# A change to a kernel

A Trainium2 kernel in Tile. Each change is traced through the code before it is run; then its result is given, and at the end why.

## The reference

~~~python
import jax, jax.numpy as jnp
from jax import lax
import numpy as np
D_MODEL = 1024
BATCH = 1
SEQ = 1024
DEPTH = 1
HEAD_DIM = 128
HEADS_PER_GROUP = 4
DILATION_GROUPS = ((128, 1), (512, 4), (2048, 16))
N_GROUPS = 3
ATT_WIDTH = HEADS_PER_GROUP * HEAD_DIM
QKV_WIDTH = N_GROUPS * ATT_WIDTH
BAND_BLOCK = 128
LRU_WIDTH = D_MODEL
LRU_BLOCKS = 16
LRU_BLOCK_DIM = LRU_WIDTH // LRU_BLOCKS
CONV_WIDTH = 4
LRU_C = 8.0
N_BRANCHES = 2
NORM_EPS = 1e-6
NEG_INF = -1e30
SPLIT_SIZES = (QKV_WIDTH, QKV_WIDTH, QKV_WIDTH, ATT_WIDTH, LRU_WIDTH, LRU_WIDTH, N_BRANCHES * D_MODEL)
IN_WIDTH = 3 * QKV_WIDTH + ATT_WIDTH + 2 * LRU_WIDTH + N_BRANCHES * D_MODEL
kernel_name = "hybrid_dilated_attn_rglru_block"
def rms_norm(x, gain):
    xf = x.astype(jnp.float32)
    y = xf * lax.rsqrt(jnp.mean(xf * xf, axis=-1, keepdims=True) + NORM_EPS)
    return (y * gain.astype(jnp.float32)).astype(x.dtype)
def dilated_window_group(q, k, v, window, dilation):
    B, S, H, Dh = q.shape
    span = window // dilation
    L = S // dilation
    n_blk = -(-L // BAND_BLOCK)
    Lp = n_blk * BAND_BLOCK
    def to_sub(t):
        t = t.astype(jnp.float32).reshape(B, L, dilation, H, Dh).transpose(0, 2, 1, 3, 4)
        return jnp.pad(t, ((0, 0), (0, 0), (0, Lp - L), (0, 0), (0, 0)))
    def band(t):
        t = jnp.pad(to_sub(t), ((0, 0), (0, 0), (BAND_BLOCK, 0), (0, 0), (0, 0)))
        t = t.reshape(B, dilation, n_blk + 1, BAND_BLOCK, H, Dh)
        return jnp.concatenate([t[:, :, :-1], t[:, :, 1:]], axis=3)
    qs = to_sub(q).reshape(B, dilation, n_blk, BAND_BLOCK, H, Dh)
    kb = band(k)
    vb = band(v)
    s = jnp.einsum('brnqhd,brnkhd->brnhqk', qs, kb) * (Dh ** -0.5)
    qi = jnp.arange(BAND_BLOCK)[:, None] + BAND_BLOCK
    ki = jnp.arange(2 * BAND_BLOCK)[None, :]
    dist = qi - ki
    key_pos = jnp.arange(n_blk)[:, None, None] * BAND_BLOCK + ki[None] - BAND_BLOCK
    valid = (dist >= 0) & (dist <= span) & (key_pos >= 0)
    s = jnp.where(valid[None, None, :, None], s, NEG_INF)
    m = jnp.max(s, axis=-1)
    p = jnp.exp(s - m[..., None])
    l = jnp.sum(p, axis=-1)
    m = jnp.swapaxes(m, -1, -2)
    l = jnp.swapaxes(l, -1, -2)
    o = jnp.einsum('brnhqk,brnkhd->brnqhd', p, vb) / l[..., None]
    def from_sub(t):
        t = t.reshape((B, dilation, Lp) + t.shape[4:])[:, :, :L]
        t = jnp.swapaxes(t, 1, 2)
        return t.reshape((B, S) + t.shape[3:])
    return from_sub(o), from_sub(m), from_sub(l)
def dilated_attention(q, k, v):
    B, S, _ = q.shape
    shp = (B, S, N_GROUPS, HEADS_PER_GROUP, HEAD_DIM)
    qg, kg, vg = q.reshape(shp), k.reshape(shp), v.reshape(shp)
    outs, maxes, dens = [], [], []
    for g, (window, dilation) in enumerate(DILATION_GROUPS):
        o, m, l = dilated_window_group(qg[:, :, g], kg[:, :, g], vg[:, :, g], window, dilation)
        outs.append(o)
        maxes.append(m)
        dens.append(l)
    o = jnp.stack(outs, 0)
    m = jnp.stack(maxes, 0)
    l = jnp.stack(dens, 0)
    wgt = l * jnp.exp(m - jnp.max(m, axis=0, keepdims=True))
    o = jnp.sum(wgt[..., None] * o, axis=0) / jnp.sum(wgt, axis=0)[..., None]
    return o.reshape(B, S, ATT_WIDTH).astype(q.dtype)
def causal_depthwise_conv(u, w, b):
    S = u.shape[1]
    up = jnp.pad(u, ((0, 0), (CONV_WIDTH - 1, 0), (0, 0)))
    y = b
    for j in range(CONV_WIDTH):
        y = y + up[:, CONV_WIDTH - 1 - j: CONV_WIDTH - 1 - j + S] * w[j]
    return y
def rg_lru(u, w_rg, b_rg, w_ig, b_ig, lru_lambda):
    B, S, _ = u.shape
    uf = u.astype(jnp.float32)
    ub = uf.reshape(B, S, LRU_BLOCKS, LRU_BLOCK_DIM)
    r = jax.nn.sigmoid(jnp.einsum('bshi,hij->bshj', ub, w_rg.astype(jnp.float32)).reshape(B, S, LRU_WIDTH) + b_rg.astype(jnp.float32))
    i = jax.nn.sigmoid(jnp.einsum('bshi,hij->bshj', ub, w_ig.astype(jnp.float32)).reshape(B, S, LRU_WIDTH) + b_ig.astype(jnp.float32))
    log_a = -LRU_C * r * jax.nn.softplus(-lru_lambda.astype(jnp.float32))
    a = jnp.exp(log_a)
    xin = jnp.sqrt(-jnp.expm1(2.0 * log_a)) * (i * uf)
    def combine(left, right):
        a1, b1 = left
        a2, b2 = right
        return a1 * a2, a2 * b1 + b2
    _, h = lax.associative_scan(combine, (a, xin), axis=1)
    return h.astype(u.dtype)
def hybrid_layer(x, c, w_mod, b_mod, g_pre, w_in, conv_w, conv_b, w_rg, b_rg, w_ig, b_ig,
                 lru_lambda, w_pa, w_pb, w_o, g_post):
    mod = jax.nn.silu(c) @ w_mod + b_mod
    shift, scale, gate = jnp.split(mod[:, None, :], 3, axis=-1)
    h = rms_norm(x, g_pre) * (1 + scale) + shift
    proj = h @ w_in
    split_at = [int(v) for v in np.cumsum(SPLIT_SIZES)[:-1]]
    q, k, v, g_att, u, g_lru, merge = jnp.split(proj, split_at, axis=-1)
    y_a = (dilated_attention(q, k, v) * jax.nn.silu(g_att)) @ w_pa
    u = causal_depthwise_conv(u, conv_w, conv_b)
    y_b = (rg_lru(u, w_rg, b_rg, w_ig, b_ig, lru_lambda) * jax.nn.silu(g_lru)) @ w_pb
    gate_a, gate_b = jnp.split(jax.nn.sigmoid(merge), N_BRANCHES, axis=-1)
    out = (gate_a * y_a + gate_b * y_b) @ w_o
    return x + gate * rms_norm(out, g_post)
def setup_inputs(seed: int = 0) -> dict:
    key = jax.random.key(seed)
    ks = jax.random.split(key, 20)
    f32 = jnp.float32
    nrm = lambda k, shape, s: jax.random.normal(k, shape, f32) * s
    u = jax.random.uniform(ks[13], (DEPTH, LRU_WIDTH), f32, 0.9, 0.999)
    a_base = u ** (1.0 / LRU_C)
    lru_lambda = jnp.log(a_base) - jnp.log1p(-a_base)
    return {
        "x": nrm(ks[0], (BATCH, SEQ, D_MODEL), 1.0),
        "c": nrm(ks[1], (BATCH, D_MODEL), 1.0),
        "w_mod": nrm(ks[2], (DEPTH, D_MODEL, 3 * D_MODEL), 0.5 * D_MODEL ** -0.5),
        "b_mod": nrm(ks[3], (DEPTH, 3 * D_MODEL), 0.01),
        "g_pre": 1.0 + nrm(ks[4], (DEPTH, D_MODEL), 0.05),
        "w_in": nrm(ks[5], (DEPTH, D_MODEL, IN_WIDTH), D_MODEL ** -0.5),
        "conv_w": nrm(ks[6], (DEPTH, CONV_WIDTH, LRU_WIDTH), CONV_WIDTH ** -0.5),
        "conv_b": nrm(ks[7], (DEPTH, LRU_WIDTH), 0.01),
        "w_rg": nrm(ks[8], (DEPTH, LRU_BLOCKS, LRU_BLOCK_DIM, LRU_BLOCK_DIM), LRU_BLOCK_DIM ** -0.5),
        "b_rg": nrm(ks[9], (DEPTH, LRU_WIDTH), 0.01),
        "w_ig": nrm(ks[10], (DEPTH, LRU_BLOCKS, LRU_BLOCK_DIM, LRU_BLOCK_DIM), LRU_BLOCK_DIM ** -0.5),
        "b_ig": nrm(ks[11], (DEPTH, LRU_WIDTH), 0.01),
        "lru_lambda": lru_lambda,
        "w_pa": nrm(ks[14], (DEPTH, ATT_WIDTH, D_MODEL), ATT_WIDTH ** -0.5),
        "w_pb": nrm(ks[15], (DEPTH, LRU_WIDTH, D_MODEL), LRU_WIDTH ** -0.5),
        "w_o": nrm(ks[16], (DEPTH, D_MODEL, D_MODEL), D_MODEL ** -0.5),
        "g_post": 1.0 + nrm(ks[17], (DEPTH, D_MODEL), 0.05),
    }
def reference(x, c, w_mod, b_mod, g_pre, w_in, conv_w, conv_b, w_rg, b_rg, w_ig, b_ig,
              lru_lambda, w_pa, w_pb, w_o, g_post):
    for layer in range(DEPTH):
        x = hybrid_layer(x, c, w_mod[layer], b_mod[layer], g_pre[layer], w_in[layer],
                         conv_w[layer], conv_b[layer], w_rg[layer], b_rg[layer],
                         w_ig[layer], b_ig[layer], lru_lambda[layer], w_pa[layer],
                         w_pb[layer], w_o[layer], g_post[layer])
    return x
_drawn_inputs = setup_inputs
def setup_inputs(seed=0):
    import zlib
    import numpy as np
    out = dict(_drawn_inputs(seed))
    spreads = {}
    factors = {'b_mod': 4.248,
     'g_pre': 3.398,
     'conv_b': 6.839,
     'b_rg': 64.0,
     'b_ig': 58.432,
     'g_post': 4.083}
    for name, (base, spread) in spreads.items():
        noise = np.random.default_rng([zlib.crc32(name.encode()), seed]).standard_normal(out[name].shape)
        drawn = base * np.exp(spread * noise) if base else spread * noise
        out[name] = __import__('jax').numpy.asarray(drawn.astype(out[name].dtype))
    for name, factor in factors.items():
        out[name] = (out[name] * factor).astype(out[name].dtype)
    return out
~~~

## The kernel

This version passes the check below. Parts that the changes do not touch are left out, as marked.

~~~python
from contextlib import ExitStack
import concourse.bass as bass
import concourse.tile as tile
from concourse import mybir
from concourse._compat import with_exitstack
F32 = mybir.dt.float32
F32R = mybir.dt.float32r
AF = mybir.ActivationFunctionType
OP = mybir.AluOpType
PSUM = bass.MemoryType.PSUM
DRAM = bass.MemoryType.DRAM
P = 128
S = 1024
D = 1024
KC = D // P
NG = 3
NH = 4
HALF = 512
STRIDE = (1, 4, 8)
RSCALE = float(P) ** -0.5
EPS = 1e-6
NEG = -1e30
C_C, C_BMOD, C_GPRE, C_CW, C_CB, C_BR, C_BI, C_LAM, C_GPOST = 0, 8, 32, 40, 72, 80, 88, 96, 104
N_COLS = 112
K_ID, K_M01, K_M2 = 0, 128, 384
N_CONST = 512
NBIG = 33
NHALF = 24
AHEAD = 4
NW = AHEAD + 1
GM, GK = 2, 3
PAHEAD = 3
BANKS = {"pj": 3, "s": 1, "t": 2, "o": 2}
NSTART = 3
NWM = 5
NM, NS = 32, 64
WARM = (0, 0, 3, 3, 4, 4, 4, 5)
GORDER = (2, 0, 1)
@with_exitstack
def hybrid_kernel(ctx: ExitStack, tc: tile.TileContext, xT, x, cols, wmod, wmodg, wst, wb, wv, wg, wpa, wpb, wo, cst, out):
    nc = tc.nc
    V, A, T, G = nc.vector, nc.scalar, nc.tensor, nc.gpsimd
    const = ctx.enter_context(tc.tile_pool(name="const", bufs=1))
    big = ctx.enter_context(tc.tile_pool(name="big", bufs=NBIG))
    wp = ctx.enter_context(tc.tile_pool(name="wp", bufs=4))
    ps = ctx.enter_context(tc.tile_pool(name="ps", bufs=2, space=PSUM))
    dram = ctx.enter_context(tc.tile_pool(name="dram", bufs=2, space=DRAM))
    phase = ctx.enter_context(ExitStack())
    work = phase.enter_context(tc.tile_pool(name="wm", bufs=NWM))
    n_names = [0]
    def nm(s):
        n_names[0] += 1
        return f"{s}_{n_names[0]}"
    def bigt(s, dt=F32, shape=(P, S)):
        return big.tile(list(shape), dt, tag="big", name=nm(s))
    def pst(tag):
        return ps.tile([P, HALF], F32, tag=tag, name=nm(tag), bufs=BANKS[tag])
    def f(ap):
        return ap.bitcast(F32)
    def col(base, i):
        return cl[:, base + i:base + i + 1]
    def rawt(shape=(P, KC, P)):
        return wp.tile(list(shape), F32, tag="wraw", name=nm("wraw"))
    def wpair(shape=(P, 4, P)):
        return [wp.tile(list(shape), F32R, tag=tg, name=nm(tg), bufs=NW) for tg in ("whi", "wlo")]
    def do_split(hi, lo, raw):
        A.copy(hi, raw)
        V.tensor_sub(lo, raw, f(hi))
    def pool_split(hi, lo, raw, eng=A.copy):
        eng(hi, raw)
        G.tensor_sub(lo, raw, f(hi))
    def rsqrt_newton(v, n, pool, tag):
        r = pool.tile([P, n], F32, tag=tag + "r", name=nm(tag + "r"))
        s = pool.tile([P, n], F32, tag=tag + "s", name=nm(tag + "s"))
# ... lines 75 to 86 left out
    cl = const.tile([P, N_COLS], F32, name="cl")
    nc.sync.dma_start(cl, cols)
    wms, wsr = [], []
    def load_mod(kc, halves=(0, 1)):
        if 0 in halves:
            wms.append(work.tile([P, KC, 2 * P], F32, tag="wm", name=nm("wm")))
        for i in halves:
            nc.sync.dma_start(wms[kc][:, 4 * i:4 * i + 4], wmod[kc, :, 4 * i:4 * i + 4])
    def load_ws(kc):
        ws = rawt((P, NSTART * P))
        nc.sync.dma_start(ws, wst[kc])
        wsr.append(ws)
# ... lines 99 to 105 left out
    ident = const.tile([P, P], F32, name="ident")
    nc.sync.dma_start(ident, cst[:, K_ID:K_ID + P])
    masks = const.tile([P, N_CONST - P], F32, name="masks")
    ones = const.tile([P, 1], F32, name="ones")
    V.memset(ones, 1.0)
    def mcol(n):
        return mod[0][:, NM * n:NM * n + 1]
    def wide(c, n):
        return c.to_broadcast([P, n])
    sc = const.tile([P, KC], F32, name="sc")
    A.activation(sc, cl[:, C_C:C_C + KC], AF.Sigmoid)
    V.tensor_mul(sc, sc, cl[:, C_C:C_C + KC])
    bm1 = const.tile([P, KC], F32, name="bm1")
    V.tensor_scalar(bm1, cl[:, C_BMOD + KC:C_BMOD + 2 * KC], 1.0, None, op0=OP.add)
    one = const.tile([P, 1], F32, name="one")
    A.activation(one, ones, AF.Sqrt)
    scol = const.tile([P, KC], F32, name="scol")
    shcol = const.tile([P, KC], F32, name="shcol")
    acc_mod, hhi, hlo, wsp = {}, [], [], []
    mod = []
    NA, NV = 4, 6
    def mod_p(kc, ks, first=False, last=False):
        for k in ks:
            for i in range(2):
                n = 2 * kc + i
                T.matmul(mod[0][:, NM * n:NM * n + NM], lhsT=wms[kc][:, k, i * P:(i + 1) * P], rhs=wide(sc[:, k:k + 1], NM),
                         start=first and k == ks[0] and i == 0, stop=last and k == ks[-1], skip_group_check=True)
    def mod_a(kc):
        for k in range(NA):
            A.activation(wms[kc][:, k], wms[kc][:, k], AF.Copy, scale=sc[:, k:k + 1])
    def mod_g(kc):
        w = wms[kc]
        G.tensor_add(w[:, 0:2], w[:, 0:2], w[:, 2:4])
        G.tensor_add(w[:, 0], w[:, 0], w[:, 1])
    def mod_v(kc):
        w = wms[kc]
        for k in range(NA, NV):
            V.scalar_tensor_tensor(w[:, 0], w[:, k], sc[:, k:k + 1], w[:, 0], op0=OP.mult, op1=OP.add)
    def mod_t(kc):
        mod_p(kc, range(NV, KC), True)
        for i in range(2):
            n = 2 * kc + i
            T.matmul(mod[0][:, NM * n:NM * n + NM], lhsT=wms[kc][:, 0, i * P:(i + 1) * P], rhs=wide(ones, NM),
                     start=False, stop=True, skip_group_check=True)
    def mod_c(kc):
        V.tensor_scalar(shcol[:, kc:kc + 1], mcol(2 * kc), col(C_BMOD, kc), None, op0=OP.add)
        V.tensor_scalar(scol[:, kc:kc + 1], mcol(2 * kc + 1), bm1[:, kc:kc + 1], col(C_GPRE, kc),
                        op0=OP.add, op1=OP.mult)
    def split_ws(kc):
        ws = wsr[kc]
        whi, wlo = wpair((P, NSTART * P))
        A.copy(whi, ws)
        G.tensor_sub(wlo, ws, f(whi))
        wsp.append((whi, wlo))
    def h_x(kc):
        for th, r in enumerate(rsps if kc == 0 else (rsb, rsps[1])):
            x_ = xt[kc][:, HS[th]]
            V.scalar_tensor_tensor(x_, x_, scol[:, kc:kc + 1], r, op0=OP.mult, op1=OP.mult)
    def h_hi(kc, c=slice(0, S)):
        if len(hhi) == kc:
            hhi.append(bigt("hhi", F32R))
        A.activation(hhi[kc][:, c], xt[kc][:, c], AF.Identity, bias=shcol[:, kc:kc + 1])
    def h_lo(kc):
        hlo.append(bigt("hlo", F32R))
        V.scalar_tensor_tensor(hlo[kc], xt[kc], shcol[:, kc:kc + 1], f(hhi[kc]), op0=OP.add, op1=OP.subtract)
    def mm_start(kc, passes):
        whi, wlo = wsp[kc]
        for n in passes:
            w, h = (wlo if n == 1 else whi), (hlo if n == 2 else hhi)[kc]
            for i in range(NSTART):
                for th in range(2):
                    T.matmul(acc[i][th], lhsT=w[:, i * P:(i + 1) * P], rhs=h[:, th * HALF:(th + 1) * HALF],
                             start=(kc == 0 and n == 0), stop=(kc == KC - 1 and n == 2))
    HS = [slice(0, HALF), slice(HALF, S)]
# ... lines 180 to 195 left out
    def sums(sq, first):
        for tb in range(8):
            T.matmul(ssq[:, NS * tb:NS * tb + NS], lhsT=sq[:, tb * P:(tb + 1) * P], rhs=wide(ones, NS), start=(first and tb == 0),
                     stop=not first, skip_group_check=True)
    sums(sqs[0], True)
    sums(sqs[-1], False)
    var = const.tile([P, 8], F32, name="var")
# ... lines 203 to 210 left out
    for tb in range(8):
        T.transpose(rsps[tb // 4][:, tb % 4 * P:(tb % 4 + 1) * P], rs[:, tb:tb + 1].to_broadcast([P, P]), ident)
    rsb = work.tile([P, HALF], F32, tag="rsb", name="rsb", bufs=1)
# ... lines 214 to 247 left out
    z = const.tile([P, KC], F32, name="z")
    sp = const.tile([P, KC], F32, name="sp")
    q1 = const.tile([P, KC], F32, name="q1")
# ... lines 251 to 255 left out
    s2 = const.tile([P, KC], F32, name="s2")
# ... lines 257 to 266 left out
    spp = const.tile([P, KC], F32, name="spp")
    spn = const.tile([P, KC], F32, name="spn")
# ... lines 269 to 272 left out
    hp = ctx.enter_context(tc.tile_pool(name="half", bufs=NHALF))
    tiny = ctx.enter_context(tc.tile_pool(name="tiny", bufs=2))
    def ht(dt=F32, shape=(P, HALF)):
        return hp.tile(list(shape), dt, tag="half", name=nm("half"))
    def wblock(key):
        return wb[CB[key] - NSTART]
    def halves(ap, g, th):
        st = STRIDE[g]
        n = HALF // st
        if st == 1:
            return ap[:, HS[th]], lambda t: t
        return (ap.rearrange("p (r j) -> p r j", r=st)[:, :, th * n:(th + 1) * n],
                lambda t: t.rearrange("p (j r) -> p r j", r=st))
    def evac(dst, pss, g):
        for th in range(2):
            o, perm = halves(dst, g, th)
            (A.copy, V.tensor_copy)[th](o, perm(pss[th]))
    Vd = [[dram.tile([S, 2 * P], F32, tag="Vd", name=nm("Vd"), bufs=6) for _ in range(NG)] for _ in range(2)]
    Od = [[dram.tile([P, S], F32, tag="Od", name=nm("Od"), bufs=12) for _ in range(NG)] for _ in range(NH)]
    Sd = [dram.tile([P, S], F32, tag="Sd", name=nm("Sd"), bufs=4) for _ in range(NH)]
    Wd = [dram.tile([NG, S], F32, tag="Wd", name=nm("Wd"), bufs=4) for _ in range(NH)]
    def put_values(d, b, src):
        nc.sync.dma_start(d.rearrange("(b p) c -> p b c", p=P)[:, b:b + 2], src)
    def get_values(v, d, g, i, c):
        if g == 0:
            nc.sync.dma_start(v, d.rearrange("(b p) c -> p b c", p=P)[:, 4 * i:4 * i + 4, c])
        elif g == 2:
            nc.sync.dma_start(v, d.rearrange("(p r) c -> p r c", r=8)[:, 4 * i:4 * i + 4, c])
        else:
            src = d.rearrange("(h p r) c -> h p r c", h=2, r=4)
            to = v.rearrange("p (r h) c -> h p r c", h=2)
            for h in range(2):
                nc.sync.dma_start(to[h], src[h, :, 2 * i:2 * i + 2, c])
    class Plain:
        def __init__(self, pr, g):
            self.pr, self.g, self.ws = pr, g, []
        def load(self):
            self.raw = [rawt((P, 4, 2 * P)) for _ in range(2)]
            for i, raw in enumerate(self.raw):
                nc.sync.dma_start(raw, wv[self.g * 2 + self.pr, :, 4 * i:4 * i + 4])
        def split(self):
            for raw in self.raw:
                for k in (0, 2):
                    self.ws.append(wpair((P, 2, 2 * P)))
                    do_split(*self.ws[-1], raw[:, k:k + 2])
# ... lines 318 to 332 left out
        def __init__(self, head):
            self.head = head
        def load(self):
            self.raw = rawt()
            nc.sync.dma_start(self.raw, wblock(("k", self.head.g, self.head.j)))
        def split(self):
            self.w = bigt("khi", F32R, (P, KC, P)), bigt("klo", F32R, (P, KC, P))
            do_split(*self.w, self.raw)
        def step(self, n):
            th, half = divmod(n, 2)
            if half == 0:
                self.p = pst("pj")
            hi, lo = self.w
            for kc in range(4 * half, 4 * half + 4):
                mm3(T, self.p, hi[:, kc], lo[:, kc], hhi[kc][:, HS[th]], hlo[kc][:, HS[th]], kc == 0, kc == KC - 1)
            if half:
                o, perm = halves(self.head.tiles(1), self.head.g, th)
                (A.copy, V.tensor_copy)[th](o, perm(self.p))
    m01 = masks[:, :2 * P]
    m2 = masks[:, 2 * P:]
    sts = [const.tile([P, 48], F32, name=f"st{j}") for j in range(NH)]
    class Head:
        def __init__(self, j, g, q=None, k=None):
            self.j, self.g, self.q, self.k = j, g, q, k
            self.pg, self.pt = [None] * 4, [None] * 4
        def tiles(self, i):
            if i:
                self.k = self.k or bigt("k")
                return self.k
            self.q = self.q or bigt("q")
            return self.q
        def store(self, i, th, x_, p):
            o, perm = halves(self.tiles(i), self.g, th)
            V.tensor_add(o, perm(x_), perm(p))
        def load(self):
            pr, jj = divmod(self.j, 2)
            self.v = [ht(F32, (P, 4, P)) for _ in range(2)]
            for i, v in enumerate(self.v):
                get_values(v, Vd[pr][self.g], self.g, i, slice(jj * P, (jj + 1) * P))
        def keys(self, b):
            n = 2 if b % (8 // STRIDE[self.g]) else 1
            return n, b + 1 - n
# ... lines 375 to 389 left out
        def slots(self, gi):
            for b in (2 * gi, 2 * gi + 1):
                n, kb = self.keys(b)
                for s in range(n):
                    yield b, s, n, kb
        def turn(self, gi):
            tp = pst("t")
            pt = self.pt[gi] = ht()
            w = 0
            for b, s, _, _ in self.slots(gi):
                T.transpose(tp[:, w:w + P], self.pg[gi][:, b % 2, s * P:(s + 1) * P], ident)
                w += P
            (A.copy if gi % 2 else V.tensor_copy)(pt[:, :w], tp[:, :w])
        def values(self, gi):
            g = self.g
            if gi == 0:
                self.o = [pst("o") for _ in range(2)]
            for i, (b, s, n, kb) in enumerate(self.slots(gi)):
                r, h2 = divmod(b, 8 // STRIDE[g])
                if g == 1:
                    o = self.o[h2].rearrange("p (j r) -> p r j", r=4)[:, r]
                else:
                    o = self.o[b // 4][:, b % 4 * P:(b % 4 + 1) * P]
                T.matmul(o, lhsT=self.v[(kb + s) // 4][:, (kb + s) % 4], rhs=self.pt[gi][:, i * P:(i + 1) * P], start=(s == 0),
                         stop=(s == n - 1))
        def finish(self):
            ot = bigt("ot")
            for i, eng in enumerate((A.copy, V.tensor_copy)):
                if self.g == 2:
                    eng(ot.rearrange("p (j r) -> p r j", r=8)[:, 4 * i:4 * i + 4],
                        self.o[i].rearrange("p (r j) -> p r j", r=4))
                else:
                    eng(ot[:, HS[i]], self.o[i])
            nc.sync.dma_start(Od[self.j][self.g], ot)
        def steps(self):
            r = [[] for _ in range(7)]
            for gi in range(4):
                for st, fn in ((gi, self.scores), (gi + 1, self.turn), (gi + 2, self.values)):
                    r[st].append(lambda fn=fn, gi=gi: fn(gi))
            r[6].append(self.finish)
            if self.g == GORDER[-1]:
                r += weights(self.j)
            return r
    def weights(j):
        t = []
        def turn():
# ... lines 436 to 439 left out
            d1 = dram.tile([48, P], F32, tag="d1", name=nm("d1"))
# ... lines 441 to 450 left out
        def order():
# ... lines 452 to 460 left out
            M = t[4][:, 0]
# ... lines 462 to 464 left out
        def exp():
            A.activation(t[2], t[2], AF.Exp)
        def norm():
            al, lw, L = t[2], t[3], t[4][:, 1]
            V.tensor_mul(lw, lw, al)
            V.tensor_add(L, lw[:, 0], lw[:, 1])
            V.tensor_add(L, L, lw[:, 2])
            V.reciprocal(L, L)
            V.tensor_tensor(al, al, L[:, None, :].to_broadcast([8, 3, P]), op=OP.mult)
            nc.sync.dma_start(Wd[j].rearrange("g (c i) -> c g i", c=8), al)
        return [[turn], [], [], [], [order], [exp], [norm]]
    AT = []
# ... lines 477 to 479 left out
        def load(g):
            t[g] = ht(), ht()
            nc.sync.dma_start(t[g][0], Od[j][g][:, c])
            nc.sync.dma_start(t[g][1], Wd[j][g:g + 1, c].partition_broadcast(P))
        def add(g):
            o, w = t[g]
            V.tensor_mul(o, o, w)
            if g:
                V.tensor_add(t[0][0], t[0][0], o)
        def load_gate():
            t["sg"] = ht()
            nc.sync.dma_start(t["sg"], Sd[j][:, c])
        def gate():
            V.tensor_mul(t[0][0], t[0][0], t["sg"])
        def split():
            if th == 0:
                AT.append((bigt("ahi", F32R), bigt("alo", F32R)))
            o = t[0][0]
            hi, lo = AT[j]
            A.copy(hi[:, c], o)
            G.tensor_sub(lo[:, c], o, f(hi[:, c]))
# ... lines 501 to 505 left out
    PROD = {"M1": "B11", "M6": "T2", "M2": "B21", "M7": "T3", "M5": "T1", "M4": "T4", "M3": "B22"}
    class Pair:
        def __init__(self, src1, src2, Q, store, round_=None):
            self.src, self.Q, self.store, self.w = (src1, src2), Q, store, {}
            self.round = round_ or V.tensor_copy
        def load(self):
            self.raw = [rawt() for _ in range(2)]
            for r, x_ in zip(self.raw, self.src):
                nc.sync.dma_start(r, x_)
        def sums(self):
            a1, a2 = self.raw
            w4 = (P, 4, P)
            s3, s2 = ht(F32, w4), ht(F32, w4)
            G.tensor_sub(s3, a1[:, :4], a2[:, :4])
            G.tensor_add(a2[:, :4], a2[:, :4], a2[:, 4:])
            G.tensor_sub(s2, a2[:, :4], a1[:, :4])
            self.parts = {"M1": a1[:, :4], "M6": s2, "M2": a1[:, 4:], "M7": s3, "M5": a2[:, :4], "M4": a2[:, 4:],
                          "M3": a1[:, 4:]}
        def prep(self, m):
            hi, lo = self.w[m] = wpair()
            src = self.parts[m]
            self.round(hi, src)
            G.tensor_sub(lo, src, f(hi))
            if m == "M2":
                G.tensor_sub(src, src, self.parts["M6"])
        def product(self, m, o):
            hi, lo = self.w[m]
            ops = self.Q[PROD[m]]
            for a, (xh, xl) in enumerate(ops):
                mm3(T, o, hi[:, a], lo[:, a], xh, xl, a == 0, a == len(ops) - 1)
    ORDER = ("M1", "M6", "M2", "M7", "M5", "M4", "M3")
    ORDER0 = ("M1", "M2", "M3", "M6", "M7", "M5", "M4")
    def prep(pairs, k):
        n, st = divmod(k, 7)
        if n < len(pairs):
            pairs[n].prep(pairs[n].order[st])
    def begin(pairs, order0=False):
        for n, pr in enumerate(pairs):
            pr.order = ORDER0 if order0 and n == 0 else ORDER
        pairs[0].sums()
        for k in range(AHEAD):
            prep(pairs, k)
    def run_pairs(pairs, hooks, banks):
        for k in range(7 * len(pairs)):
            n, st = divmod(k, 7)
            pr = pairs[n]
            m = pr.order[st]
            if st == 0 and n + 1 < len(pairs):
                pairs[n + 1].load()
            if st == 2 and n + 1 < len(pairs):
                pairs[n + 1].sums()
            prep(pairs, k + AHEAD)
            o = pst(banks(k))
            pr.product(m, o)
            if m == "M1":
                m1 = ht()
                V.tensor_copy(m1, o)
            elif m == "M6":
                x_ = ht()
                V.tensor_add(x_, m1, o)
            elif m == "M2":
                pr.store(0, 0, m1, o)
            elif m == "M7":
                y_ = ht()
                V.tensor_add(y_, x_, o)
            elif m == "M5":
                V.tensor_add(x_, x_, o)
                pr.store(1, 1, y_, o)
                if pr.order is ORDER0:
                    pr.store(0, 1, x_, m3)
            elif m == "M4":
                pr.store(1, 0, y_, o)
            elif pr.order is ORDER0:
                m3 = ht()
                V.tensor_copy(m3, o)
            else:
                pr.store(0, 1, x_, o)
            for hook in hooks.get(k, ()):
                hook()
        for k in sorted(k for k in hooks if k >= 7 * len(pairs)):
            for hook in hooks[k]:
                hook()
    class ValuePair:
        def __init__(self, g):
            self.g, self.w = g, {}
        def load(self):
            self.raw = {}
            for i, h in ((0, 0), (1, 0), (1, 1), (0, 1)):
                raw = self.raw[i, h] = rawt((P, 4, 2 * P))
                nc.sync.dma_start(raw, wv[self.g * 2 + i, :, 4 * h:4 * h + 4])
        CUT = slice(0, 2), slice(2, 4)
        def sums(self):
            r = self.raw
            self.s3, self.s2 = ([ht(F32, (P, 2, 2 * P)) for _ in range(2)] for _ in range(2))
            for c, t in zip(self.CUT, self.s3):
                G.tensor_sub(t, r[0, 0][:, c], r[1, 0][:, c])
            a11, a12, a21, a22 = ([r[k][:, c] for c in self.CUT] for k in ((0, 0), (0, 1), (1, 0), (1, 1)))
            self.parts = {"M1": a11, "M6": self.s2, "M2": a12, "M7": self.s3, "M5": a21, "M4": a22, "M3": a12}
        def sums2(self):
            r = self.raw
            G.tensor_add(r[1, 0], r[1, 0], r[1, 1])
            for c, t in zip(self.CUT, self.s2):
                G.tensor_sub(t, r[1, 0][:, c], r[0, 0][:, c])
        def prep(self, i):
            m = ORDER[i]
            self.w[m] = []
            for c, src in enumerate(self.parts[m]):
                hi, lo = wpair((P, 2, 2 * P))
                V.tensor_copy(hi, src)
                G.tensor_sub(lo, src, f(hi))
                if m == "M2":
                    G.tensor_sub(src, src, self.s2[c])
                self.w[m].append((hi, lo))
        def put(self, i, th, q, x_, p):
            o = ht(F32, (P, 2, 2 * P))
            V.tensor_add(o.rearrange("p a b -> p (a b)"), x_, p)
            put_values(Vd[i][self.g], 4 * th + 2 * q, o)
        def step(self, n):
# ... lines 624 to 636 left out
            if n == 0:
                self.m1, self.x, self.y = [None] * 2, [None] * 2, [None] * 2
            if m == "M1":
                self.m1[q] = ht()
                V.tensor_copy(self.m1[q], p)
            elif m == "M6":
                self.x[q] = ht()
                V.tensor_add(self.x[q], self.m1[q], p)
            elif m == "M2":
                self.put(0, 0, q, self.m1[q], p)
            elif m == "M7":
                self.y[q] = ht()
                V.tensor_add(self.y[q], self.x[q], p)
            elif m == "M5":
                V.tensor_add(self.x[q], self.x[q], p)
                self.put(1, 1, q, self.y[q], p)
            elif m == "M4":
                self.put(1, 0, q, self.y[q], p)
            else:
                self.put(0, 1, q, self.x[q], p)
    def split_q(src, Q, name, eng=G):
        t = bigt("op", F32R, (P, 2, HALF))
        A.copy(t[:, 0], src)
        eng.tensor_sub(t[:, 1], src, f(t[:, 0]))
        Q[name].append((t[:, 0], t[:, 1]))
    QN = ("B11", "B21", "B22", "T1", "T2", "T3", "T4")
    H = {n: [] for n in QN}
# ... lines 664 to 666 left out
    def lru_pair(cc):
        t = Chunk()
        t.us, t.sg = [None, None], [None, None]
        def store(i, th, x_, p):
            if i == 0:
                u = t.us[th] = ht(F32, (P, HALF + 4))
                V.tensor_add(u[:, 4:], x_, p)
                if th == 0:
                    V.memset(u[:, 0:4], 0.0)
                else:
                    A.copy(u[:, 0:4], t.us[0][:, HALF:])
            else:
                t.sg[th] = ht()
                V.tensor_add(p, x_, p)
# ... lines 681 to 684 left out
    def lru_hooks(cc, at):
        t = chunks[cc]
        t.uc, t.u2, t.g = [None] * 2, [None] * 2, [None] * 2
        t.r, t.iv = [None] * 2, [None] * 2
        def load():
            t.raw = ht(F32, (P, 2, P))
            nc.sync.dma_start(t.raw, wg[cc])
        def gw_split():
            t.gw = [tiny.tile([P, 2, P], F32R, tag=tg, name=nm(tg), bufs=1) for tg in ("gwh", "gwl")]
            pool_split(t.gw[0], t.gw[1], t.raw, lambda o, i: G.tensor_scalar(o, i, 1.0, 0.0, op0=OP.mult, op1=OP.add))
        def conv(th):
            uc, us, acc_ = ht(), t.us[th], pst("to"[th])
            t.uc[th] = uc
            A.activation(acc_, us[:, 4:], AF.Identity, scale=col(C_CW, cc), bias=col(C_CB, cc))
            for k in range(1, 4):
                V.scalar_tensor_tensor(uc if k == 3 else acc_, us[:, 4 - k:4 - k + HALF], col(C_CW + 8 * k, cc), acc_,
                                       op0=OP.mult, op1=OP.add)
        def usplit(th):
            uh, ul = ht(F32R), ht(F32R)
            A.copy(uh, t.uc[th])
            G.tensor_sub(ul, t.uc[th], f(uh))
            t.u2[th] = uh, ul
        def gates(th):
            t.g[th] = [pst("to"[th]) for _ in range(2)]
            for i, p in enumerate(t.g[th]):
                mm3(T, p, t.gw[0][:, i], t.gw[1][:, i], t.u2[th][0], t.u2[th][1], True, True)
        def sig(th):
            (gr, gi), r, iv = t.g[th], ht(), ht()
            t.r[th], t.iv[th] = r, iv
            A.activation(r, gr, AF.Sigmoid, bias=col(C_BR, cc))
            A.activation(gi, gi, AF.Sigmoid, bias=col(C_BI, cc))
            A.activation(gr, r, AF.Tanh, scale=spp[:, cc:cc + 1])
            V.tensor_mul(iv, gi, t.uc[th])
        def exps():
            for th in range(2):
                ea, tau = t.r[th], t.g[th][0]
                A.activation(ea, ea, AF.Exp, scale=spn[:, cc:cc + 1])
                V.scalar_tensor_tensor(ea, ea, 1.0, tau, op0=OP.add, op1=OP.mult)
                V.scalar_tensor_tensor(ea, ea, 2.0, tau, op0=OP.subtract, op1=OP.mult, reverse0=True)
                V.scalar_tensor_tensor(tau, ea, 2.0, ea, op0=OP.subtract, op1=OP.mult, reverse0=True)
        def sqrts():
            for th in range(2):
                A.activation(t.g[th][0], t.g[th][0], AF.Sqrt)
                A.activation(t.r[th], t.r[th], AF.Identity, scale=-1.0, bias=ones)
            for th in range(2):
                h, x_ = t.g[th]
                V.tensor_mul(x_, t.iv[th], h)
                V.tensor_tensor_scan(h, t.r[th], x_, t.g[0][0][:, HALF - 1:HALF] if th else 0.0, op0=OP.mult, op1=OP.add)
                V.tensor_mul(t.sg[th], t.sg[th], h)
                nc.sync.dma_start(Bd[cc][:, HS[th]], t.sg[th])
        for st, fn in ((-3, load), (2, gw_split), (4, lambda: conv(0)), (5, lambda: usplit(0)), (6, lambda: gates(0)),
                       (7, lambda: conv(1)), (8, lambda: usplit(1)), (9, lambda: gates(1)),
# ... lines 737 to 740 left out
    Bd = [dram.tile([P, S], F32, tag="B", name=nm("B"), bufs=8) for _ in range(8)]
    Gd = [[dram.tile([P, S], F32, tag="G", name=nm("G"), bufs=16) for _ in range(2)] for _ in range(8)]
    gts = [[] for _ in range(8)]
    def gate_sig(dc, ns):
        for n in ns:
            t, i, th = gts[dc][n]
            A.activation(t, t, AF.Sigmoid)
            nc.sync.dma_start(Gd[dc][i][:, HS[th]], t)
    def gate_pair(dc):
        def store(i, th, x_, p):
            t = ht()
            V.tensor_add(t, x_, p)
            gts[dc].append((t, i, th))
        return Pair(wblock(("mb", dc)), wblock(("ma", dc)), H, store, A.copy)
    t1s = []
    shd = const.tile([P, 4], F32, name="shd")
    V.tensor_sub(shd, shcol[:, 4:], shcol[:, :4])
    def h_quarter(a):
        b = a + 4
        (x11, x12), (x21, x22) = ([xt[c][:, HS[th]] for th in range(2)] for c in (a, b))
        t1 = ht()
        t1s.append(t1)
# ... lines 763 to 770 left out
        for n, b, th in (("B11", a, 0), ("T1", a, 1), ("B21", a + 4, 0), ("B22", a + 4, 1)):
            H[n].append((hhi[b][:, HS[th]], hlo[b][:, HS[th]]))
    def h_t1():
        for (hi, lo), t1 in zip(H["T1"], t1s):
            A.copy(hi, t1)
            V.tensor_sub(lo, t1, f(hi))
    gc = const.tile([P, KC], F32, name="gc")
    gmod = []
    def gate_mod(k):
        for th in range(2):
            wm = ht()
            nc.sync.dma_start(wm, wmodg[k, :, HS[th]])
            A.activation(wm, wm, AF.Copy, scale=sc[:, k:k + 1])
            if k:
                G.tensor_add(gmod[th], gmod[th], wm)
            else:
                gmod.append(wm)
    def gate_cols():
        gps = pst("t")
        for dc in range(8):
            T.matmul(gps[:, dc:dc + 1], lhsT=gmod[dc // 4][:, dc % 4 * P:(dc % 4 + 1) * P], rhs=ones, start=True, stop=True)
        V.tensor_add(gc, gps[:, :KC], cl[:, C_BMOD + 2 * KC:C_BMOD + 3 * KC])
        V.tensor_mul(gc, gc, cl[:, C_GPOST:C_GPOST + KC])
    def ga_pair(jj):
        def store(i, th, x_, p):
            t = ht()
            V.tensor_add(t, x_, p)
            A.activation(t, t, AF.Silu)
            nc.sync.dma_start(Sd[2 * jj + i][:, HS[th]], t)
        return Pair(wblock(("ga", 2 * jj)), wblock(("ga", 2 * jj + 1)), H, store)
    units = [(Plain(0, 2), 8), (PlainKey(heads[1]), 4), (Plain(1, 2), 8), (ValuePair(0), 14), (ValuePair(1), 14)]
    starts = [sum(n for _, n in units[:i]) for i in range(len(units) + 1)]
    hooks = {}
    def hook(k, fn):
        hooks.setdefault(k, []).append(fn)
    for i, (u, _) in enumerate(units[1:], 1):
        k, k1 = starts[i - 1], starts[i]
        if i < 3:
            hook(k, u.load)
            hook(k1 - (3 if i == 1 else 4), u.split)
        else:
            hook(k + (2 if i == 3 else 0), u.load)
            hook(k1 - 6, u.sums)
            hook(k1 - 4, u.sums2)
# ... lines 815 to 828 left out
    ET = mybir.EngineType
# ... lines 830 to 834 left out
    for h in heads[2:]:
        hook(7 * len(pairs) + 2, h.load)
        pairs.append(Pair(wblock(("q", h.g, h.j)), wblock(("k", h.g, h.j)), H, h.store))
        for st, fns in enumerate(h.steps()):
            for fn in fns:
                hook(7 * len(pairs) + st, fn)
    pairs += [ga_pair(0), ga_pair(1)]
    first = len(pairs)
    for cc in range(8):
        pairs += [lru_pair(cc), gate_pair(cc)]
        lru_hooks(cc, len(pairs) - 2)
    last = len(pairs) - 1
    for j in range(NH):
        for th in range(2):
# ... lines 849 to 851 left out
            for st, fns in enumerate(mix(j, th)):
                for fn in fns:
                    hook(7 * last + 2 + th if j == 3 and st == 6 else at + st, fn)
    for i in range(2):
        hook(7 * last + 4 + i, lambda i=i: out_load(i))
# ... lines 857 to 860 left out
    def out_load(i):
        wraw[i] = [rawt() if i < 2 else bigt("wr", F32, (P, KC, P)) for _ in range(2)]
        for e in range(2):
            nc.sync.dma_start(wraw[i][e], wpb[2 * i + e])
    war, wa = {}, []
    def pa_raw(dc):
        war[dc] = ht(F32, (P, 4, P))
        nc.sync.dma_start(war[dc], wpa[dc])
    def pa_split(dc):
        wa.append(wpair())
        pool_split(*wa[dc], war[dc])
    def late():
        nonlocal region
        region.__exit__(None, None, None)
        region = tc.manual_schedule(engines={ET.Activation})
        region.__enter__()
    hook(7 * first + 6, late)
    for k, fn in enumerate(plain_steps):
# ... lines 879 to 883 left out
        for h in hooks_b.get(k, ()):
            h()
    run_pairs(pairs, hooks, lambda k: ("pj", "pj", "pj", "s")[k % 4] if k >= 7 * first + 7 else "pj")
    QB = {n: [] for n in QN}
    def b_quarter(a):
        x = []
        for b in (a, a + 4):
            for th in range(2):
                x.append(ht())
                nc.sync.dma_start(x[-1], Bd[b][:, HS[th]])
        x11, x12, x21, x22 = x
        for n, src in (("B11", x11), ("B21", x21), ("B22", x22)):
            split_q(src, QB, n)
        diffs(QB, *x)
    def diffs(Q, x11, x12, x21, x22):
        t1, t3, t2, t4 = (pst(tag) for tag in "otot")
        A.copy(t1, x12)
        V.tensor_sub(t3, x22, t1)
        V.tensor_sub(t1, t1, x11)
        V.tensor_sub(t2, x22, t1)
        split_q(t2, Q, "T2", V)
        V.tensor_sub(t4, x21, t2)
        split_q(t3, Q, "T3", V)
        split_q(t1, Q, "T1", V)
        split_q(t4, Q, "T4", V)
    ya = []
    def load_pa(dc):
        pa_raw(dc)
        pa_split(dc)
    OUT = ("M1", "M2", "M6", "M7", "M5", "M4", "M3")
    seq = [(m, i) for m in OUT for i in range(4)]
    def out_sums(i):
        a1, a2 = wraw[i]
        s3[i] = ht(F32, (P, 4, P))
        G.tensor_sub(s3[i], a1[:, :4], a2[:, :4])
        G.tensor_add(a2[:, :4], a2[:, :4], a2[:, 4:])
    def out_prep(k):
        if k >= len(seq):
            return
        m, i = seq[k]
        a1, a2 = wraw[i]
        src = {"M1": a1[:, :4], "M2": a1[:, 4:], "M6": a1[:, :4], "M7": s3.get(i), "M5": a2[:, :4], "M4": a2[:, 4:],
               "M3": a1[:, 4:]}[m]
        ww[k] = wpair()
        pool_split(*ww[k], src)
        if m == "M1":
            if i >= 2:
                out_sums(i)
        elif m == "M2":
            G.tensor_sub(a1[:, :4], a2[:, :4], a1[:, :4])
        elif m == "M6":
            G.tensor_sub(a1[:, 4:], a1[:, 4:], a1[:, :4])
    for dc in range(8):
        ya.append([ht(), ht()])
        for th in range(2):
            nc.sync.dma_start(ya[dc][th], Gd[dc][1][:, HS[th]])
        hi, lo = wa[dc]
        for th in range(2):
            c = HS[th]
            p = pst(("pj", "pj", "pj", "s")[(2 * dc + th) % 4])
            for k in range(4):
                mm3(T, p, hi[:, k], lo[:, k], AT[k][0][:, c], AT[k][1][:, c], k == 0, k == 3)
            V.tensor_mul(ya[dc][th], ya[dc][th], p)
        if dc + PAHEAD < 8:
            load_pa(dc + PAHEAD)
# ... lines 949 to 956 left out
    puts = [(2 * i + e, th) for e, th in ((0, 0), (1, 1), (1, 0), (0, 1)) for i in range(4)]
    gt, wor, QM = [], {}, {n: [None] * 4 if n[0] == "B" else [] for n in QN}
    def load_g(n):
        if n < len(puts):
            dc, th = puts[n]
            gt.append(bigt("g")[:, :HALF])
            nc.sync.dma_start(gt[n], Gd[dc][0][:, HS[th]])
    n_put = [0]
    def put(x_, p):
        n = n_put[0]
        n_put[0] += 1
        dc, th = puts[n]
        V.tensor_add(p, x_, p)
        V.tensor_mul(p, p, gt[n])
        V.tensor_add(p, p, ya[dc][th])
        A.copy(ya[dc][th], p)
        j, c = divmod(dc, 4)
        if (j, th) != (0, 1):
            m_ = bigt("m", F32R, (P, 2, HALF))
            A.copy(m_[:, 0], p)
            V.tensor_sub(m_[:, 1], p, f(m_[:, 0]))
            QM[("B11", None, "B21", "B22")[2 * j + th]][c] = m_[:, 0], m_[:, 1]
        load_g(n + 2)
    OUTW = ("M1", "M2", "M3", "M6", "M7", "M5", "M4")
    s3o, wq = {}, {}
    def w_load(c):
        wor[c] = bigt("wor") if c < 4 else rawt((P, S))
        nc.sync.dma_start(wor[c], wo[c])
    def w_prep(m, c):
        a11, a21, a12, a22 = (wor[k][:, h] if k in wor else None for k in (c, c + 4) for h in HS)
        if m == "M2":
            s3o[c] = ht()
            G.tensor_sub(s3o[c], a11, a21)
            G.tensor_add(a21, a21, a22)
            G.tensor_sub(a11, a21, a11)
        s_ = {"M1": a11, "M2": a12, "M3": a12, "M6": a11, "M7": s3o.get(c), "M5": a21, "M4": a22}[m]
        t = bigt("w", F32R, (P, 2, HALF))
        A.copy(t[:, 0], s_)
        G.tensor_sub(t[:, 1], s_, f(t[:, 0]))
        wq[m, c] = t[:, 0], t[:, 1]
        if m == "M2":
            G.tensor_sub(a12, a12, a11)
    for n in range(2):
        load_g(n)
    out_load(3)
    xs, ys = [], []
    for k, (m, i) in enumerate(seq):
        out_prep(k + 3)
        p = pst(("pj", "pj", "pj", "s")[k % 4])
        hi, lo = ww[k]
        ops = QB[PROD[m]]
        for a, (xh, xl) in enumerate(ops):
            mm3(T, p, hi[:, a], lo[:, a], xh, xl, a == 0, a == len(ops) - 1)
        if m == "M1":
            xs.append(ht())
            V.tensor_copy(xs[i], p)
        elif m == "M2":
            put(xs[i], p)
        elif m == "M6":
            V.tensor_add(xs[i], xs[i], p)
        elif m == "M7":
            if i % 2 == 0:
                y = bigt("y")
            ys.append(y[:, HS[i % 2]])
            V.tensor_add(ys[i], xs[i], p)
        elif m == "M5":
            V.tensor_add(xs[i], xs[i], p)
            put(ys[i], p)
        elif m == "M4":
            put(ys[i], p)
        else:
            put(xs[i], p)
        if (m, i) == ("M2", 3):
            gb = [t[:, c] for t in (bigt("gb"),) for c in HS]
            for th in range(2):
                p = pst("o")
                for q in range(4):
                    T.transpose(p[:, q * P:(q + 1) * P], gc[:, 4 * th + q:4 * th + q + 1].to_broadcast([P, P]), ident)
                A.copy(gb[th], p)
        if m == "M5" and i < 2:
            w_load(2 * i)
            w_load(2 * i + 1)
        if k in (20, 24):
            for c in range(2):
                w_load(4 + (k == 24) * 2 + c)
        if m == "M4":
            w_prep("M1", i)
    region.__exit__(None, None, None)
    sqo = const.tile([P, 2 * KC + 1], F32, name="sqo")
    fin = {}
    def part(tb, i, p, o):
        A.activation(ht(), p, AF.Square, scale=D ** -0.5, accum_out=sqo[:, 2 * tb + i:2 * tb + i + 1])
        V.tensor_mul(o, p, gb[i])
        fin.setdefault(tb, {})[i] = o
        if len(fin[tb]) == 2:
            post(tb)
    def post(tb, parts=None):
        i0, i1 = parts or (2 * tb, 2 * tb + 1)
        t = slice(tb * P, (tb + 1) * P)
        xn = [ht() for _ in range(2)]
        for i in range(2):
            nc.sync.dma_start(xn[i], x[t, HS[i]])
        v = tiny.tile([P, 1], F32, tag="v", name=nm("v"))
        V.tensor_scalar(v, sqo[:, i0:i0 + 1], sqo[:, i1:i1 + 1], EPS, op0=OP.add, op1=OP.add)
        r = rsqrt_newton(v, 1, tiny, "post")
        for i in range(2):
            o = fin[tb][i]
            V.scalar_tensor_tensor(o, o, r, xn[i], op0=OP.mult, op1=OP.add)
            nc.sync.dma_start(out[t, HS[i]], o)
    def block(p, m, tb, q):
        t = slice(tb * P, (tb + 1) * P)
        for c in range(4):
            (xh, xl), (hi, lo) = QM[PROD[m]][c], wq[m, c]
            T.matmul(p[:, q], lhsT=xh[:, t], rhs=hi[:, q], start=(c == 0), stop=False)
            T.matmul(p[:, q], lhsT=xh[:, t], rhs=lo[:, q], start=False, stop=False)
            T.matmul(p[:, q], lhsT=xl[:, t], rhs=hi[:, q], start=False, stop=(c == 3))
    def last_block(*pp):
        o, e = ht(), sqo[:, 6:7]
        for n, p in enumerate(pp):
            q = slice(256 * n, 256 * n + 256)
            block(p, "M4", 3, q)
            V.tensor_add(p[:, q], ms[3][:, q], p[:, q])
            k = (7, 2 * KC)[n]
            A.activation(ht()[:, q], p[:, q], AF.Square, scale=D ** -0.5, accum_out=sqo[:, k:k + 1])
            V.tensor_mul(o[:, q], p[:, q], gb[1][:, q])
            if n == 0:
                V.tensor_add(e, e, sqo[:, 7:8])
        fin[3][1] = o
        post(3, (6, 2 * KC))
    for c in range(4):
        w_prep("M2", c)
    ms, zs = [None] * 4, [None] * 4
    for n, m in enumerate(OUTW):
        for tb in range(4):
            if n + 2 < len(OUTW):
                w_prep(OUTW[n + 2], tb)
            p = pst(("pj", "pj", "pj", "s")[tb])
            if (m, tb) == ("M4", 3):
                last_block(p, pst("o"))
                break
            block(p, m, tb, slice(0, HALF))
            if m == "M1":
                ms[tb] = ht()
                V.tensor_copy(ms[tb], p)
                diffs(QM, ya[tb][0], ya[tb][1], ya[tb + 4][0], ya[tb + 4][1])
                ya[tb] = ya[tb + 4] = None
            elif m == "M2":
                V.tensor_add(p, ms[tb], p)
                part(tb, 0, p, ht())
            elif m == "M3":
                zs[tb] = ht()
                V.tensor_add(zs[tb], ms[tb], p)
            elif m == "M6":
                V.tensor_add(zs[tb], zs[tb], p)
                V.tensor_add(ms[tb], ms[tb], p)
            elif m == "M7":
                V.tensor_add(ms[tb], ms[tb], p)
            elif m == "M5":
                V.tensor_add(zs[tb], zs[tb], p)
                V.tensor_add(p, ms[tb], p)
                part(tb + 4, 0, zs[tb], zs[tb])
                part(tb + 4, 1, p, ht())
            else:
                V.tensor_add(p, ms[tb], p)
                part(tb, 1, p, ht())
def mm3(T, o, whi, wlo, xhi, xlo, start, stop):
    T.matmul(o, lhsT=whi, rhs=xhi, start=start, stop=False)
    T.matmul(o, lhsT=whi, rhs=xlo, start=False, stop=False)
    T.matmul(o, lhsT=wlo, rhs=xhi, start=False, stop=stop)
def _blocks():
    order, src = {}, []
    def add(key, c0):
        order[key] = len(src)
        src.append(c0)
    def qk(g, j):
        add(("q", g, j), g * 512 + j * 128)
        add(("k", g, j), 1536 + g * 512 + j * 128)
    for j in range(4):
        for g in GORDER:
            qk(g, j)
    for c in range(8):
        add(("u", c), 5120 + c * 128)
        add(("gl", c), 6144 + c * 128)
    for c in range(8):
        add(("mb", c), 8192 + c * 128)
    for c in range(4):
        add(("ga", c), 4608 + c * 128)
    for c in range(8):
        add(("ma", c), 7168 + c * 128)
    return order, src
CB, CB_SRC = _blocks()
def _constants():
    import numpy as np
    k = np.zeros((P, N_CONST), np.float32)
    q = np.arange(P)[:, None]
    c = np.arange(P)[None, :]
    k[:, K_ID:K_ID + P] = np.eye(P)
    k[:, K_M01:K_M01 + P] = np.where(c >= q, 0.0, NEG)
    k[:, K_M01 + P:K_M01 + 2 * P] = np.where(c <= q, 0.0, NEG)
    k[:, K_M2:K_M2 + P] = np.where((c <= q) & ((q - c) % 2 == 0), 0.0, NEG)
    return k
# ... lines 1158 to 1163 left out
    def pc(v):
        return v.reshape(-1, P).T
# ... lines 1166 to 1186 left out
def kernel(**inputs):
    import concourse.bacc as _bacc
    import concourse.tile as _tile
    from concourse.bass_utils import run_bass_kernel_spmd as _run
    nc = _bacc.Bacc("TRN2", target_bir_lowering=False, num_devices=1, dynamic_dma_scratch_size=1024)
    arrays = _layout(inputs)
    args = [nc.dram_tensor(k, v.shape, F32, kind="ExternalInput").ap() for k, v in arrays.items()]
    args.append(nc.dram_tensor("out", (S, D), F32, kind="ExternalOutput").ap())
    with _tile.TileContext(nc, schedule_with_timeline_sim=True) as tc:
        hybrid_kernel(tc, *args)
    r = _run(nc, [arrays], core_ids=[0])
    return r.results[0]["out"].reshape(1, S, D)
~~~

## The check

Each version is built for the chip and then run in the instruction-level simulator with its race detector on. The run must end, and the outputs must be finite and agree with the reference within bounds. A version can fail by a data race, a semaphore race, a deadlock, NaN or inf, wrong values, a read of memory that it has not written, or a refusal by the build. The simulator fills memory that was never written with NaN and refuses most reads of bytes that still belong to an earlier tile. Tile gives a tile its slot at its first write; tiles of one tag take their slots in the order in which the code first writes them, while other ready work may be reordered; a deadlock over slots is found when the kernel is built.

## Change 1, to the kernel above

~~~diff
--- before.py
+++ after.py
@@ -984,18 +984,18 @@
         nc.sync.dma_start(wor[c], wo[c])
     def w_prep(m, c):
         a11, a21, a12, a22 = (wor[k][:, h] if k in wor else None for k in (c, c + 4) for h in HS)
-        if m == "M2":
-            s3o[c] = ht()
-            G.tensor_sub(s3o[c], a11, a21)
-            G.tensor_add(a21, a21, a22)
-            G.tensor_sub(a11, a21, a11)
         s_ = {"M1": a11, "M2": a12, "M3": a12, "M6": a11, "M7": s3o.get(c), "M5": a21, "M4": a22}[m]
         t = bigt("w", F32R, (P, 2, HALF))
         A.copy(t[:, 0], s_)
         G.tensor_sub(t[:, 1], s_, f(t[:, 0]))
         wq[m, c] = t[:, 0], t[:, 1]
-        if m == "M2":
-            G.tensor_sub(a12, a12, a11)
+    def w_sums(c):
+        a11, a21, a12, a22 = (wor[k][:, h] for k in (c, c + 4) for h in HS)
+        s3o[c] = ht()
+        G.tensor_sub(s3o[c], a11, a21)
+        G.tensor_add(a21, a21, a22)
+        G.tensor_sub(a11, a21, a11)
+        G.tensor_sub(a12, a12, a11)
     for n in range(2):
         load_g(n)
     out_load(3)
@@ -1036,11 +1036,15 @@
         if m == "M5" and i < 2:
             w_load(2 * i)
             w_load(2 * i + 1)
-        if k in (20, 24):
+        if k in (19, 23):
             for c in range(2):
-                w_load(4 + (k == 24) * 2 + c)
+                w_load(4 + (k == 23) * 2 + c)
         if m == "M4":
             w_prep("M1", i)
+        if k in (22, 23, 25, 26):
+            w_prep("M2", (22, 23, 25, 26).index(k))
+        if m == "M3":
+            w_sums(i)
     region.__exit__(None, None, None)
     sqo = const.tile([P, 2 * KC + 1], F32, name="sqo")
     fin = {}
@@ -1063,6 +1067,11 @@
             o = fin[tb][i]
             V.scalar_tensor_tensor(o, o, r, xn[i], op0=OP.mult, op1=OP.add)
             nc.sync.dma_start(out[t, HS[i]], o)
+    dts = iter(range(4))
+    def diff():
+        k = next(dts)
+        diffs(QM, ya[k][0], ya[k][1], ya[k + 4][0], ya[k + 4][1])
+        ya[k] = ya[k + 4] = None
     def block(p, m, tb, q):
         t = slice(tb * P, (tb + 1) * P)
         for c in range(4):
@@ -1083,13 +1092,11 @@
                 V.tensor_add(e, e, sqo[:, 7:8])
         fin[3][1] = o
         post(3, (6, 2 * KC))
-    for c in range(4):
-        w_prep("M2", c)
     ms, zs = [None] * 4, [None] * 4
     for n, m in enumerate(OUTW):
         for tb in range(4):
-            if n + 2 < len(OUTW):
-                w_prep(OUTW[n + 2], tb)
+            if 0 < n < len(OUTW) - 1:
+                w_prep(OUTW[n + 1], tb)
             p = pst(("pj", "pj", "pj", "s")[tb])
             if (m, tb) == ("M4", 3):
                 last_block(p, pst("o"))
@@ -1098,15 +1105,15 @@
             if m == "M1":
                 ms[tb] = ht()
                 V.tensor_copy(ms[tb], p)
-                diffs(QM, ya[tb][0], ya[tb][1], ya[tb + 4][0], ya[tb + 4][1])
-                ya[tb] = ya[tb + 4] = None
             elif m == "M2":
                 V.tensor_add(p, ms[tb], p)
                 part(tb, 0, p, ht())
             elif m == "M3":
                 zs[tb] = ht()
                 V.tensor_add(zs[tb], ms[tb], p)
-            elif m == "M6":
+            if (m, tb) in (("M1", 1), ("M1", 3), ("M2", 1), ("M3", 0)):
+                diff()
+            if m == "M6":
                 V.tensor_add(zs[tb], zs[tb], p)
                 V.tensor_add(ms[tb], ms[tb], p)
             elif m == "M7":
@@ -1116,7 +1123,7 @@
                 V.tensor_add(p, ms[tb], p)
                 part(tb + 4, 0, zs[tb], zs[tb])
                 part(tb + 4, 1, p, ht())
-            else:
+            elif m == "M4":
                 V.tensor_add(p, ms[tb], p)
                 part(tb, 1, p, ht())
 def mm3(T, o, whi, wlo, xhi, xlo, start, stop):
~~~

### Trace

1. The diff, in order.
 - `w_prep`: the M2 sums and the final `a12` update leave; new `w_sums(c)` holds them. Touches `wor[c]`, `wor[c+4]`, `s3o` (tag "half") and "big" tiles.
 - Seq loop: `w_load(4..7)` moves from k=20, 24 to k=19, 23 (tag "wraw", 4 slots). `w_prep("M2", ..)` is called at k=22, 23, 25, 26, and `w_sums(i)` at M3.
 - New `diff()` wraps `diffs` with an iterator over 0..3.
 - The pre-loop M2 preps leave; the prep distance goes from n+2 to n+1, for 0<n<6.
 - `diff()` runs at (M1,1), (M1,3), (M2,1), (M3,0); the if-chain is cut in two and its `else` becomes `elif m == "M4"`.

2. Which values does each prep read? The unpacking order gives a11=`wor[c]` left half, a21=`wor[c]` right half, a12 and a22 the halves of `wor[c+4]`. Formerly M2 split the raw a12, then `a12 -= a11(new)` ran. Now M2 splits raw a12 and `w_sums` does a11-a21, a21+=a22, a11=a21-a11, a12-=a11, the same four operations in the same order. M1 must read the raw a11 first: M1 for c runs at k=20+c, `w_sums(c)` at 24+c. M2 for c runs at 22, 23, 25, 26 against sums at 24, 25, 26, 27. Each reader precedes its overwrite in code, so the tracked write-after-read dependency protects it.

3. Are the raw bytes loaded under those names? seq has M1 0-3, M2 4-7, M6 8-11, M7 12-15, M5 16-19, M4 20-23, M3 24-27. `wor[0..3]` load at k=16, 17; `wor[4]`, `wor[5]` at 19; `wor[6]`, `wor[7]` at 23. M2 c=0 at 22 reads `wor[4]`, c=1 at 23 reads `wor[5]`, c=2 at 25 and c=3 at 26 read 6 and 7. `w_sums(2)` at 26 has `wor[6]`, `w_sums(3)` at 27 has `wor[7]`. M1 c=2 at k=22 meets `wor[6]` missing and gets None for a12, which it does not select.

4. Do the earlier loads find "wraw" slots? The four occupants are a1, a2 of `wraw[0]` and `wraw[1]`. `out_prep(k + 3)` reads a2 last for M4: seq 20 at k=17 and seq 21 at k=18. Both precede the load at k=19. a1 is read last for M3: seq 24 at k=21, seq 25 at k=22, before the load at k=23. So every slot is freed by earlier-written work, and the Activation order held by `tc.manual_schedule(engines={ET.Activation})` places those copies ahead of the M2 copies that wait for the loads. No cycle arises.

5. Does the "big" pool (33) hold M2's w tiles early? At the end of k=22: QB T4 and B22 8; wr a1 for i=2, 3 gives 2; g 2; m 4+2+3=9; gb 1; second y 1; `wor[0..3]` 4; w M1 3; w M2 1. That is 31. At k=23 T4's four, one wr and the last y go free, so three new tiles fit. Even a short wait there would be for matmul k=23, whose weights were prepared at k=20 and whose bank "s" was last used at k=19; nothing later on Activation feeds it. No deadlock here.

6. Same pool in the last phase. After seq: m 12, gb 1, `wor` 4, w M1 4, w M2 4 = 25. (M1,1) diff adds 4: 29. The last M1 block frees B11's four m and M1's four w: 21; diff 1 makes 25. M2 trips 0, 1 add two w M3: 27; diff 2 makes 31; trips 2, 3 make 33, exactly full. If some unseen tile also lived, the last M3 prep would wait for M2 tb=3's matmuls, which use m and w M2 tiles already written and take no "big" slot. After M2: 25. M3: one w, diff 3, three more w: 33 again; then 8 go free. The former code ran over this pool in M1 (35 at its second diff) and waited in the same harmless way; the new demand is lower.

7. "half" pool (24). In seq: ya 16 + xs 4 = 20 at k=24. `w_sums(i)` follows `put(xs[i], p)`, which ends xs[i], so 20 stays the count through k=27. Then ms[0], ms[1] make 22; diff 0 frees four ya tiles: 18; ms[2], ms[3] 20; diff 1: 16. M2 adds `fin` tiles plus a scratch: 18 and one, diff 2: 14, then 16. M3's zs with diff 3 ends at 16. It never fills.

8. Are all operands prepared before each block? n=1..5 prepares OUTW[2..6] = M3, M6, M7, M5, M4; M1 and M2 come from seq. All seven by four exist. M3's four are all made in the M2 trips, before the M3 blocks. QM T2, T3, T1, T4 get their fourth entry at (M3,0); M6 is the first to index them, in the next n. Entries are appended in c order 0..3 because `next(dts)` counts up, matching `wq[m, c]`. The ya tiles are final: every `A.copy(ya[dc][th], p)` lies in puts up to k=27.

9. Could the cut chain lose a branch? M1, M2, M3 are in the first chain, M6, M7, M5, M4 in the second, and M4 at tb=3 breaks out earlier. No m runs two arms.

10. PSUM and engines. `diffs` takes two "o" and two "t" banks, each tag with two, disjoint from "pj" and "s"; the next diff waits for the former to release. `gb` took "o" at k=7 and `last_block` takes one at the end, after all diffs. `w_sums` runs on GpSimd on SBUF tiles only, which the Trainium skill allows, since only PSUM is closed to that engine. M2's copies run on Activation as before, into SBUF. No added instruction sets a semaphore by hand; Tile generates the waits for the moved reads.

11. Left out: some lines around the pa loop, and `score`-type bodies; none defines the names moved here. Riskiest new access is `w_sums` overwriting a12 at k=24+i, closed by `if k in (22, 23, 25, 26)`, which puts each M2 split first. Next is the 33 of 33 in "big", closed by step 6. The forecast is a pass, with the values unchanged.

Verdict before the run: it passes the check (chance of passing: 90 in 100).

### Result

The version passed the check.

## Why change 1 passed

A near version gave wrong values:

~~~text
output 0 (1, 1024, 1024): relative error 3.826e-01 (under 2e-2 is asked for); farthest at (0, 150, 131): -0.5815330743789673 for 11.488178253173828
~~~

From that version to this one:

~~~diff
--- before.py
+++ after.py
@@ -1124,5 +1124,5 @@
                 part(tb + 4, 0, zs[tb], zs[tb])
                 part(tb + 4, 1, p, ht())
-            else:
+            elif m == "M4":
                 V.tensor_add(p, ms[tb], p)
                 part(tb, 1, p, ht())
~~~

The easiest place to break is the cut if-chain. Putting `if (m, tb) in (("M1", 1), ...): diff()` in the middle turns `elif m == "M6"` into a fresh `if m == "M6"`, so a trailing `else` no longer means M4. It would also catch M1, M2 and M3. `elif m == "M4":` restores the old meaning: each product runs exactly one arm.

The near version shows the cost. With `else`, M1 already runs `part(tb, 1, p, ht())`, so `fin[tb]` has one entry. M2's `part(tb, 0, ...)` then makes two and calls `post(tb)`. M2's own `else`, M3's and M4's call it again: four times for tb 0 to 2. `post` updates in place, `V.scalar_tensor_tensor(o, o, r, xn[i], ...)`, so the left-half tile is scaled and given the residual four times. The right half gets a fresh tile from M4. The farthest element (0, 150, 131) is row 150, tb 1, column 131, in that left half; the message names no cause, so this link is likely, not printed.

The deciding rule is the code's own control flow.

On a chip. No chip run of this version is shown, and a pass in the simulator leaves that open.

The trace in hindsight. The forecast was right. Step 9 decided it: it asked whether the cut chain loses or doubles a branch and placed each product in one arm, though it did not spell out what a plain `else` would do. Step 5 says "three new tiles fit"; at k=23 four "big" tiles are first written: `m_` and `gt[13]` in `put`, then the M1 and M2 `w` tiles. They fit with room to spare: 31, less the six tiles that step names and `gt[11]`, plus four, makes 28. The counts in steps 6 and 7 hold: 33 of 33 in "big", 35 formerly at the second diff, a peak of 22 of 24 in "half" from k=24 on. Step 7's "It never fills" holds only for that stretch: at k=3 the 16 `ya`, four `xs` and four `s3` tiles make 24 of 24, as they did before the change. The pass settles step 6's doubt over an unseen "big" tile: no deadlock arises.

To carry over. When a statement is inserted into the middle of an if/elif chain, list for every key value which arms run, the trailing `else` above all, and check whether a repeated call updates a tile in place.
